# Two-layer transformer trunk: gated FFNs, windowed attention, spatial gating, split-float32r matmuls

A Trainium2 kernel in Tile, and a series of changes to it. Each change is traced through the code, then its result is given.

The kernel runs six sublayers over 256 tokens, in each layer an FFN, a mixing block with attention and spatial gating, and a second FFN. A `Stream` loads weight units into four `raw` tiles on the sync queue; ScalarE copies each into a float32r `h`, VectorE writes the remainder `lo`, and TensorE multiplies in three passes. `project` ends each sublayer with the norms and residual and starts the next sublayer's first matmuls. In `Mix.middle` the dictionary `todo` holds deferred stages, keyed by slot and half, which `pairs` runs between weight units. The framework gives pool slots at first write, frees them after a tile's last accessor, and adds every semaphore wait from the order in which the code reads and writes tiles.

## The inputs

The reference program's inputs, by name, type and shape:

~~~text
x: float32 [1, 256, 1024]
ffn1_pre_g: float32 [2, 1024]
ffn1_w1: float32 [2, 1024, 5632]
ffn1_w2: float32 [2, 2816, 1024]
ffn1_post_g: float32 [2, 1024]
mix_pre_g: float32 [2, 1024]
w_in: float32 [2, 1024, 5376]
attn_sinks: float32 [2, 16]
sgu_ln_g: float32 [2, 1024]
sgu_ln_b: float32 [2, 1024]
sgu_w: float32 [2, 8, 128, 128]
sgu_b: float32 [2, 8, 128]
w_attn_branch: float32 [2, 1024, 1024]
w_sgu_branch: float32 [2, 1024, 1024]
w_out: float32 [2, 1024, 1024]
mix_post_g: float32 [2, 1024]
ffn2_pre_g: float32 [2, 1024]
ffn2_w1: float32 [2, 1024, 5632]
ffn2_w2: float32 [2, 2816, 1024]
ffn2_post_g: float32 [2, 1024]
~~~

## The kernel

This version passes the check below.

~~~python
from contextlib import ExitStack
import concourse.bass as bass
import concourse.tile as tile
from concourse import mybir
from concourse._compat import with_exitstack
from concourse.masks import make_identity
F32 = mybir.dt.float32
F32R = mybir.dt.float32r
I32 = mybir.dt.int32
AF = mybir.ActivationFunctionType
ALU = mybir.AluOpType
PSUM = bass.MemoryType.PSUM
P = 128
D = 1024
KD = D // P
S = 256
NT = S // P
F = 2816
FC = F // P
FA = 4
DEPTH = 2
NH = 16
NKV = 2
HD = 64
G = 8
RMS_EPS = 1e-6
LN_EPS = 1e-5
MASK = -1e30
RING = 9
RAW = 4
STAG = 4
AHEAD = 7
HOLD = 4
LEAD = (9, 7, 5, 2)
LEAD_MIX = (6, 5, 4, 3)
AMONG = {1: "m8", 3: "n8"}
TURN = 1
TURN1 = 1
CUT = 128
WARM = (11, 8)
ATTEND = (27, 32, 38, 44, 50, 56)
GATING = (9, 10, 11, 12)
@with_exitstack
def trunk(ctx: ExitStack, tc: tile.TileContext, a: dict, out: bass.AP):
    nc = tc.nc
    def pool(name, bufs, **kw):
        return ctx.enter_context(tc.tile_pool(name=name, bufs=bufs, **kw))
    const = pool("const", 1)
    rawp = pool("raw", RAW)
    ring = pool("ring", RING)
    xtp = pool("xt", 1)
    m8 = pool("m8", 6)
    n8 = pool("n8", 2)
    t4 = pool("t4", 2)
    t2 = pool("t2", 6)
    kvp = pool("kv", 1)
    gp = pool("gp", 2)
    lay = pool("lay", 1)
    tiny = pool("tiny", 4)
    tiny2 = pool("tiny2", 2)
    mm = pool("mm", 8, space=PSUM)
    ctx.enter_context(tc.manual_schedule())
    ids = [0]
    def new(p, shape, tag, dt=F32, **kw):
        ids[0] += 1
        return p.tile(shape, dt, tag=tag, name=f"{tag}_{ids[0]}", **kw)
    def f(ap):
        return ap.bitcast(F32)
    def flat(ap):
        return ap.rearrange("p a b -> p (a b)")
    class Stream:
        def __init__(self):
            self.src, self.where = [], []
            self.raw, self.split = {}, {}
            self.loaded = self.ready = 0
            self.free = RING
            self.rest = None
            self.slip = False
        def add(self, src, where="ring"):
            self.src.append(src)
            self.where.append(where)
            return len(self.src) - 1
        def load(self, n):
            while self.loaded < min(n, len(self.src)):
                u = self.loaded
                self.raw[u] = new(rawp, [P, 1024], "raw")
                nc.sync.dma_start(self.raw[u], self.src[u])
                self.loaded += 1
        def upto(self, n, spare=0):
            while self.ready < min(n, len(self.src)):
                u = self.ready
                if self.where[u] == "ring":
                    if self.free <= spare:
                        return
                    self.free -= 1
                self.load(u + 1)
                if self.where[u] == "ring":
                    h, lo = new(ring, [P, 1024], "wh", F32R), new(ring, [P, 1024], "wl", F32R)
                else:
                    at = self.where[u]
                    both = new({"m8": m8, "n8": n8}[at], [P, 2, 1024], at, F32R)
                    h, lo = both[:, 0, :], both[:, 1, :]
                nc.scalar.copy(h, self.raw[u])
                self.split[u] = (h, lo)
                self.ready += 1
                self.low()
                self.rest = u
                if not self.slip:
                    self.low()
        def low(self):
            if self.rest is not None:
                u = self.rest
                self.rest = None
                h, lo = self.split[u]
                nc.vector.tensor_tensor(out=lo, in0=self.raw.pop(u), in1=f(h), op=ALU.subtract)
                self.load(u + 1 + RAW)
        def __getitem__(self, u):
            self.upto(u + 1)
            if self.rest == u:
                self.low()
            return self.split[u]
        def done(self, u):
            self.free += self.where[u] == "ring"
    st = Stream()
    def split(h, lo, src):
        nc.scalar.copy(h, src)
        nc.vector.tensor_tensor(out=lo, in0=src, in1=f(h), op=ALU.subtract)
    def halves():
        return [slice(h * 512, (h + 1) * 512) for h in range(2)]
    def square(parts, h, src):
        junk = new(t2, [P, 512], "t2")
        nc.scalar.activation(junk, src, AF.Square, accum_out=parts[:, h:h + 1])
    def rsqrt(sums):
        ys, ws = [], []
        for v, k in sums:
            y = new(tiny, [P, 1], "ry")
            nc.vector.tensor_scalar(out=y.bitcast(I32), in0=v.bitcast(I32), scalar1=-0.5,
                                    scalar2=float(0x5F3759DF + (k << 23)), op0=ALU.mult, op1=ALU.add)
            ys.append(y)
        for v, k in sums:
            w = new(tiny, [P, 1], "rw")
            nc.vector.tensor_scalar(out=w, in0=v, scalar1=-0.5 / 4.0 ** k, scalar2=None, op0=ALU.mult)
            ws.append(w)
        for _ in range(3):
            ts = []
            for y, w in zip(ys, ws):
                t = new(tiny, [P, 1], "rt")
                nc.vector.scalar_tensor_tensor(out=t, in0=y, scalar=w, in1=y, op0=ALU.mult, op1=ALU.mult)
                ts.append(t)
            for i, t in enumerate(ts):
                y = new(tiny, [P, 1], "ry")
                nc.vector.scalar_tensor_tensor(out=y, in0=t, scalar=1.5, in1=ys[i], op0=ALU.add, op1=ALU.mult)
                ys[i] = y
        return ys
    def total(parts):
        v = new(tiny, [P, 1], "rv")
        nc.vector.scalar_tensor_tensor(out=v, in0=parts[:, 0:1], scalar=D * RMS_EPS, in1=parts[:, 1:2],
                                       op0=ALU.add, op1=ALU.add)
        return v
    def bank():
        return new(mm, [P, 512], "mm")
    def transpose4(src, c0):
        ps = bank().rearrange("p (a b) -> p a b", a=4)
        for k in range(4):
            nc.tensor.transpose(ps[:, k, :], src[:, (c0 + k) * P:(c0 + k + 1) * P], ident)
        return ps
    def rows_of(t):
        return slice(t * P, (t + 1) * P)
    def gain(name, l):
        g = new(gp, [P, D], "gain")
        nc.sync.dma_start(g, a[name][l:l + 1, :].partition_broadcast(P))
        return g
    def diagonal(rs):
        n = len(rs)
        dg = new(t2, [P, n, P], "t2")
        for i, r in enumerate(rs):
            nc.vector.tensor_scalar(out=dg[:, i, :], in0=ident, scalar1=r, scalar2=None, op0=ALU.mult)
        return dg
    def spread(dg):
        n = dg.shape[1]
        ps = bank()[:, 0:n * P]
        nc.tensor.matmul(ps, ones, flat(dg), start=True, stop=True)
        rb = new(t2, [P, n, P], "t2")
        nc.scalar.copy(flat(rb), ps)
        return rb
    def bc4(ap):
        return ap.unsqueeze(1).to_broadcast([P, 4, P])
    def passes(o, sh, sl, wh, wl, which, start, stop):
        every = ((sh, wh), (sh, wl), (sl, wh))
        for i in which:
            nc.tensor.matmul(o, every[i][0], every[i][1], start=start and i == 0, stop=stop and i == 2)
    def feature_major(o, u, ah, al):
        wh, wl = st[u]
        for k in range(KD):
            ks = slice(k * P, (k + 1) * P)
            nc.tensor.matmul(o, wh[:, ks], ah[:, k, :], start=(k == 0), stop=False)
            nc.tensor.matmul(o, wh[:, ks], al[:, k, :], start=False, stop=False)
            nc.tensor.matmul(o, wl[:, ks], ah[:, k, :], start=False, stop=(k == KD - 1))
        st.done(u)
    def feature_pair(o, u, both):
        wh, wl = st[u]
        wide = [(o, wh, flat(both[:, k]), k) for k in range(KD)]
        narrow = [(o[:, 0:S], wl, both[:, k, 0, :], k) for k in range(KD)]
        todo = wide[:-1] + narrow + wide[-1:]
        for i, (out_, w, x, k) in enumerate(todo):
            nc.tensor.matmul(out_, w[:, k * P:(k + 1) * P], x, start=(i == 0), stop=(i == len(todo) - 1))
        st.done(u)
    class FirstFFN:
        def __init__(self, l, i, early=()):
            self.units = list(early)
            for u in range(len(early), 8):
                self.units.append(st.add(a[f"ffn{i}_w1"][l, u], "m8" if u < HOLD else "ring"))
            self.o = [None, None]
        def begin(self, t):
            self.o[t] = [bank(), bank()]
        def steps(self, t, xth, xtl):
            def one(half, k, which=(0, 1, 2)):
                h, lo = st[self.units[half * 4 + k // 2]]
                ws = slice(k % 2 * 512, (k % 2 + 1) * 512)
                passes(self.o[t][half], xth[:, k, rows_of(t)], xtl[:, k, rows_of(t)], h[:, ws], lo[:, ws],
                       which, k == 0, k == KD - 1)
                if t == 1 and k % 2 and 2 in which:
                    st.done(self.units[half * 4 + k // 2])
            hi = [lambda k=k: one(0, k, (0, 1)) for k in range(4)]
            lo = [lambda k=k: one(0, k, (2,)) for k in range(4)]
            rest = [lambda h=h, k=k: one(h, k, (0, 1, 2)) for h in range(2) for k in range(4 * (1 - h), KD)]
            return hi, lo, rest, one
        late = 11
        turn0 = 10
        def finish(self, t, r, hts):
            o = self.o[t]
            s = new(t2, [P, 512], "t2")
            hh = new(t2, [P, 512], "t2")
            if r is None:
                nc.scalar.activation(s, o[0], AF.Silu)
                nc.vector.tensor_tensor(out=hh, in0=s, in1=o[1], op=ALU.mult)
            else:
                nc.scalar.activation(s, o[0], AF.Silu, scale=r)
                nc.vector.scalar_tensor_tensor(out=hh, in0=o[1], scalar=r, in1=s, op0=ALU.mult, op1=ALU.mult)
            def turn():
                split(hts[0][0][:, 0:FA, rows_of(t)], hts[0][1][:, 0:FA, rows_of(t)], transpose4(hh, 0))
            return turn
    class FirstMix:
        def __init__(self, l):
            self.units = [st.add(a["w_in"][l, u], "m8" if u < HOLD else "ring") for u in range(10)]
            self.o = [None, None]
            self.kv = [None, None]
        def begin(self, t):
            self.o[t] = [bank(), bank()]
        def steps(self, t, xth, xtl):
            def one(k, which):
                h, lo = st[self.units[k]]
                for i in which:
                    for o, b in zip(self.o[t], halves()):
                        passes(o, xth[:, k, rows_of(t)], xtl[:, k, rows_of(t)], h[:, b], lo[:, b],
                               (i,), k == 0, k == KD - 1)
                if t == 1 and 2 in which:
                    st.done(self.units[k])
            def two(k):
                if k == 0:
                    self.kv[t] = bank()
                h, lo = st[self.units[8 + k // 4]]
                ws = slice(k % 4 * 256, (k % 4 + 1) * 256)
                passes(self.kv[t][:, 0:256], xth[:, k, rows_of(t)], xtl[:, k, rows_of(t)], h[:, ws], lo[:, ws],
                       (0, 1, 2), k == 0, k == KD - 1)
                if t == 1 and k % 4 == 3:
                    st.done(self.units[8 + k // 4])
            hi = [lambda k=k: one(k, (0, 1)) for k in range(4)]
            lo = [lambda k=k: one(k, (2,)) for k in range(4)]
            rest = [lambda k=k: one(k, (0, 1, 2)) for k in range(4, KD)] + [lambda k=k: two(k) for k in range(KD)]
            return hi, lo, rest
        late = 6
        turn0 = 2
        def finish(self, t, r, kv):
            vs, vv, kth, ktl, lng, lnb = kv
            sc = 1.0 if r is None else r
            o2 = self.kv[t]
            kd = new(t2, [P, NKV, 2, HD], "t2")
            ksrc = o2[:, P:2 * P].rearrange("p (g d) -> p g d", g=NKV)
            for i in range(2):
                nc.vector.tensor_scalar(out=kd[:, :, i, :], in0=ksrc, scalar1=sc, scalar2=None, op0=ALU.mult)
            for o, b in zip(self.o[t], halves()):
                nc.scalar.activation(vs[:, t, b], o, AF.Gelu, scale=sc)
            vsrc = o2[:, 0:P].rearrange("p (g d) -> p g d", g=NKV)
            nc.scalar.activation(vv[:, t, :, 0, :], vsrc, AF.Copy, scale=sc)
            nc.vector.scalar_tensor_tensor(out=vv[:, t, :, 1, :], in0=vsrc, scalar=sc,
                                           in1=f(vv[:, t, :, 0, :]), op0=ALU.mult, op1=ALU.subtract)
            def turn():
                kp = bank()[:, 0:NKV * P].rearrange("p (a b) -> p a b", a=NKV)
                for g in range(NKV):
                    nc.tensor.transpose(kp[:, g, :], kd[:, g, :, :].rearrange("p r d -> p (r d)"), ident)
                nc.scalar.copy(kth[:, :, rows_of(t)], kp)
                for r in range(2):
                    b = slice(r * HD, (r + 1) * HD)
                    nc.vector.tensor_tensor(out=ktl[r][b, :, rows_of(t)], in0=kp[b], in1=f(kth[b, :, rows_of(t)]),
                                            op=ALU.subtract)
                sums = new(tiny2, [P, 2, 6], "st")
                for h in range(2):
                    nc.vector.bn_stats(sums[:, h, :], vs[:, t, h * 512:(h + 1) * 512])
                mv = new(tiny2, [P, 2], "mv")
                nc.vector.bn_aggr(mv, sums.rearrange("p a b -> p (a b)"))
                ve = new(tiny, [P, 1], "rv")
                nc.vector.tensor_scalar(out=ve, in0=mv[:, 1:2], scalar1=LN_EPS, scalar2=None, op0=ALU.add)
                rs, = rsqrt([(ve, 0)])
                nc.vector.scalar_tensor_tensor(out=vs[:, t, :], in0=vs[:, t, :], scalar=mv[:, 0:1], in1=lng,
                                               op0=ALU.subtract, op1=ALU.mult)
                nc.vector.scalar_tensor_tensor(out=vs[:, t, :], in0=vs[:, t, :], scalar=rs, in1=lnb,
                                               op0=ALU.mult, op1=ALU.add)
            return turn
    def project(units, lhs, k_post, gpost, gpre, nxt, xt, behind=None):
        n = len(units)
        n0 = n - STAG
        o = [[bank(), bank()] for _ in range(NT)]
        def one(t, c, h, b):
            lh, ll = lhs(c)
            wh, wl = st[units[c]]
            passes(o[t][h], lh[:, rows_of(t)], ll[:, rows_of(t)], wh[:, b], wl[:, b], (0, 1, 2), c == 0, c == n - 1)
        end = units[-1] + 1
        fence = end if nxt is None else nxt.first.units[-1] + 1
        lead = LEAD if n > KD else LEAD_MIX
        for c in range(n0):
            if behind:
                behind(c, 0)
            for t in range(NT):
                for h, b in enumerate(halves()):
                    one(t, c, h, b)
            st.done(units[c])
            if behind:
                behind(c, 1)
            left = n0 - 1 - c
            st.upto(min(end + lead[left], fence) if left < len(lead) else min(units[c] + AHEAD + 1, end))
        st.low()
        parts = [new(tiny2, [P, 2], "parts") for _ in range(NT)]
        og = [new(t4, [P, D], "t4") for _ in range(NT)]
        def measure(t, h):
            square(parts[t], h, o[t][h])
        def weigh_o(t, h):
            b = halves()[h]
            nc.vector.tensor_tensor(out=og[t][:, b], in0=o[t][h], in1=gpost[:, b], op=ALU.mult)
        def add(t, h, r):
            b = halves()[h]
            nc.vector.scalar_tensor_tensor(out=xs[t][:, b], in0=og[t][:, b], scalar=r, in1=xs[t][:, b],
                                           op0=ALU.mult, op1=ALU.add)
        def weigh_x(t, h):
            b = halves()[h]
            nc.vector.tensor_tensor(out=og[t][:, b], in0=xs[t][:, b], in1=gpre[:, b], op=ALU.mult)
        def scale(t, r):
            for b in halves():
                nc.vector.tensor_scalar(out=og[t][:, b], in0=og[t][:, b], scalar1=r, scalar2=None, op0=ALU.mult)
        def head(t, between=None):
            for h in range(2):
                for c in range(n0, n):
                    if h == 1 and c == n - TURN and between:
                        between()
                    one(t, c, h, halves()[h])
                    if t == h == 1:
                        st.done(units[c])
                measure(t, h)
                if h == 0:
                    weigh_o(t, 0)
        if nxt is None:
            root = new(tiny, [P, 1], "rb")
            nc.scalar.activation(root, ones[:, 0:1], AF.Sqrt)
            head(0)
            c = new(t2, [P, 512], "t2")
            nc.scalar.copy(c, o[0][1])
            nc.gpsimd.tensor_tensor(out=og[0][:, 512:D], in0=c, in1=gpost[:, 512:D], op=ALU.mult)
            r, = rsqrt([(total(parts[0]), k_post)])
            for h, b in enumerate(halves()):
                add(0, h, r)
                nc.sync.dma_start(out[rows_of(0), b], xs[0][:, b])
            head(1)
            k = 0.25 ** k_post
            vb = new(tiny, [P, 1], "rv")
            nc.vector.tensor_scalar(out=vb, in0=parts[1][:, 0:1], scalar1=D * RMS_EPS, scalar2=k, op0=ALU.add,
                                    op1=ALU.mult)
            vw = new(tiny, [P, 1], "rw")
            nc.vector.tensor_scalar(out=vw, in0=vb, scalar1=-0.5, scalar2=None, op0=ALU.mult)
            root = new(tiny, [P, 1], "rb")
            nc.scalar.activation(root, parts[1][:, 1:2], AF.Sqrt, bias=vb, scale=k)
            w = new(tiny, [P, 1], "rw")
            nc.vector.scalar_tensor_tensor(out=w, in0=parts[1][:, 1:2], scalar=-0.5 * k, in1=vw, op0=ALU.mult,
                                           op1=ALU.add)
            c0, c1, c2 = 512, 512 + CUT, D
            c = new(t2, [P, 512 - CUT], "t2")
            nc.scalar.copy(c, o[1][1][:, CUT:])
            nc.gpsimd.tensor_tensor(out=og[1][:, c1:c2], in0=c, in1=gpost[:, c1:c2], op=ALU.mult)
            r = new(tiny, [P, 1], "ry")
            nc.vector.reciprocal(r, root)
            for i in range(2):
                v = new(tiny, [P, 1], "rt")
                nc.vector.scalar_tensor_tensor(out=v, in0=r, scalar=w, in1=r, op0=ALU.mult, op1=ALU.mult)
                if i == 0:
                    nc.vector.tensor_tensor(out=og[1][:, c0:c1], in0=o[1][1][:, 0:CUT], in1=gpost[:, c0:c1],
                                            op=ALU.mult)
                y = new(tiny, [P, 1], "ry")
                nc.vector.scalar_tensor_tensor(out=y, in0=v, scalar=1.5, in1=r, op0=ALU.add, op1=ALU.mult)
                r = y
            add(1, 0, r)
            nc.sync.dma_start(out[rows_of(1), 0:512], xs[1][:, 0:512])
            add(1, 1, r)
            nc.scalar.dma_start(out[rows_of(1), 512:D], xs[1][:, 512:D])
            return None
        xth, xtl = xt
        first = nxt.first
        def turn(t, h):
            return transpose4(og[t], h * 4)
        def quarter(t, h):
            return og[t].rearrange("p (a b) -> p a b", a=KD)[:, h * 4:h * 4 + 4, :]
        def high(t, h, ps):
            nc.scalar.copy(xth[:, h * 4:h * 4 + 4, rows_of(t)], ps)
        def low(t, h, ps):
            at = (slice(None), slice(h * 4, h * 4 + 4), rows_of(t))
            nc.vector.tensor_tensor(out=xtl[at], in0=ps, in1=f(xth[at]), op=ALU.subtract)
        head(0)
        r, = rsqrt([(total(parts[0]), k_post)])
        add(0, 0, r)
        weigh_x(0, 0)
        weigh_o(0, 1)
        add(0, 1, r)
        weigh_x(0, 1)
        ps = [None, None]
        def turn00():
            ps[0] = turn(0, 0)
            high(0, 0, ps[0])
        head(1, turn00)
        low(0, 0, ps[0])
        first.begin(0)
        hi, lo, rest = first.steps(0, xth, xtl)[:3]
        for i, s in enumerate(hi):
            if i == TURN1:
                ps[1] = turn(0, 1)
                high(0, 1, ps[1])
            s()
        for s in lo:
            s()
        r1, = rsqrt([(total(parts[1]), k_post)])
        low(0, 1, ps[1])
        nsq = [new(tiny2, [P, 2], "nsq") for _ in range(NT)]
        for h, b in enumerate(halves()):
            square(nsq[0], h, xs[0][:, b])
        add(1, 0, r1)
        square(nsq[1], 0, xs[1][:, 0:512])
        weigh_o(1, 1)
        add(1, 1, r1)
        square(nsq[1], 1, xs[1][:, 512:D])
        weigh_x(1, 0)
        weigh_x(1, 1)
        r0, rn = rsqrt([(total(nsq[0]), 5), (total(nsq[1]), 5)])
        dg = diagonal([r0])
        scale(1, rn)
        st.upto(fence)
        st.low()
        for i, s in enumerate(rest):
            if i == first.late:
                turned = [turn(1, h) for h in range(2)]
                for h in range(2):
                    high(1, h, turned[h])
                    low(1, h, turned[h])
                rb = spread(dg)
                for h in range(2):
                    nc.vector.tensor_tensor(out=quarter(0, h), in0=ps[h], in1=bc4(rb[:, 0, :]), op=ALU.mult)
            s()
        nxt.prepare()
        turn0 = first.finish(0, r0, nxt.into)
        first.begin(1)
        hi, lo, rest = first.steps(1, xth, xtl)[:3]
        for i, s in enumerate(hi + lo):
            s()
            if i % 2 == 0:
                st.upto(min(st.ready + 1, first.units[-1] + 1 + AHEAD))
        for i, s in enumerate(rest):
            if i == 0:
                for h in range(2):
                    high(0, h, quarter(0, h))
                    low(0, h, quarter(0, h))
            if i == first.turn0:
                turn0()
            s()
            if i % 2:
                st.upto(min(st.ready + 1, first.units[-1] + 1 + AHEAD))
        return first.finish(1, None, nxt.into)
    class FFN:
        def __init__(self, l, i, early=()):
            self.l, self.i = l, i
            w1, w2 = a[f"ffn{i}_w1"][l], a[f"ffn{i}_w2"][l]
            self.first = FirstFFN(l, i, early)
            n = 2 * (FC - FA)
            self.cols = [st.add(w1[8 + u]) for u in range(n)]
            self.rows = [st.add(w2[u]) for u in range(FC)]
            self.into = None
            self.pre, self.post, self.k_post = f"ffn{i}_pre_g", f"ffn{i}_post_g", 4
        def prepare(self):
            self.into = [(new(m8, [P, 8, S], "m8", F32R), new(m8, [P, 8, S], "m8", F32R))]
        def lhs(self, c):
            return self.into[c // 8][0][:, c % 8, :], self.into[c // 8][1][:, c % 8, :]
        def middle(self, xt, xth, xtl, turn1, early):
            for _ in range(2):
                self.into.append((new(m8, [P, 8, S], "m8", F32R), new(m8, [P, 8, S], "m8", F32R)))
            for c in range(FA, FC):
                o = [bank(), bank()]
                us = self.cols[(c - FA) * 2:(c - FA) * 2 + 2]
                for half in range(2):
                    feature_pair(o[half], us[half], xt)
                if c == FA + 2:
                    turn1()
                s = new(t2, [P, 512], "t2")
                y = s.rearrange("p (a b) -> p a b", a=2)
                for half in range(2):
                    nc.scalar.copy(y[:, half, :], o[half][:, S:2 * S])
                    nc.vector.tensor_tensor(out=y[:, half, :], in0=o[half][:, 0:S], in1=y[:, half, :], op=ALU.add)
                    if half == 0:
                        nc.scalar.activation(y[:, 0, :], y[:, 0, :], AF.Silu)
                nc.vector.tensor_tensor(out=y[:, 1, :], in0=y[:, 0, :], in1=y[:, 1, :], op=ALU.mult)
                st.upto(us[1] + 1 + AHEAD)
                hh, hl = self.lhs(c)
                split(hh, hl, s[:, S:2 * S])
                if c == FA + 2:
                    early()
    class Mix:
        def __init__(self, l):
            self.l = l
            w = a["w_in"][l]
            self.first = FirstMix(l)
            self.u = [st.add(w[18 + j]) for j in range(KD)]
            self.q = [st.add(w[10 + j]) for j in range(KD)]
            self.gb = [st.add(w[34 + j]) for j in range(KD)]
            self.sg = [st.add(a["w_sgu_branch"][l, j]) for j in range(KD)]
            self.ga = [st.add(w[26 + j]) for j in range(KD)]
            self.at = [st.add(a["w_attn_branch"][l, j]) for j in range(KD)]
            self.rows, self.among = [], []
            for j in range(KD):
                self.rows.append(st.add(a["w_out"][l, j]))
                if j in AMONG:
                    self.among.append(st.add(a["ffn2_w1"][l, len(self.among)], AMONG[j]))
            self.into = None
            self.pre, self.post, self.k_post = "mix_pre_g", "mix_post_g", 5
        def tables(self):
            l = self.l
            self.wt = new(lay, [P, G, P], "wt")
            nc.sync.dma_start(self.wt, a["sgu_w"][:, l])
            nc.gpsimd.affine_select(out=self.wt, in_=self.wt, compare_op=ALU.is_ge, fill=0.0, base=0,
                                    pattern=[[0, G], [1, P]], channel_multiplier=-1)
            self.sb = new(lay, [P, G, P], "sb")
            nc.sync.dma_start(self.sb, a["sgu_b"][l:l + 1].partition_broadcast(P))
        def prepare(self):
            vs = new(n8, [P, NT, D], "n8")
            vv = new(kvp, [P, NT, NKV, 2, HD], "vv", F32R)
            kth = new(kvp, [P, NKV, S], "kth", F32R)
            self.into = (vs, vv, kth, ktl, gain("sgu_ln_g", self.l), gain("sgu_ln_b", self.l))
        def lhs(self, c):
            return self.mh[:, c, :], self.ml[:, c, :]
        def gating(self, g):
            vs = self.into[0]
            ps = bank().rearrange("p (a b c) -> p a b c", a=2, b=NT)
            for i in range(2):
                for n in range(NT):
                    nc.tensor.matmul(ps[:, i, n, :], vs[:, n, (g + i) * P:(g + i + 1) * P], self.wt[:, g + i, :],
                                     start=True, stop=True)
            yield 1
            y = new(t2, [P, 2, NT, P], "t2")
            nc.vector.tensor_tensor(out=y, in0=ps, in1=self.sb[:, g:g + 2, :].unsqueeze(2).to_broadcast([P, 2, NT, P]),
                                    op=ALU.add)
            yf = y.rearrange("p a n t -> p a (n t)")
            nc.vector.tensor_tensor(out=yf, in0=yf, in1=self.ut[:, g:g + 2, :], op=ALU.mult)
            yield 1
            nc.scalar.copy(self.ysh[:, g:g + 2, :], yf)
            yield 1
            nc.vector.tensor_tensor(out=self.ysl[:, g:g + 2, :], in0=yf, in1=f(self.ysh[:, g:g + 2, :]),
                                    op=ALU.subtract)
        def attend(self, g, n, heads):
            _, vv, kth, ktl = self.into[:4]
            l, qs_, yah, yal = self.l, self.qs, self.yah, self.yal
            nh = len(heads)
            order = heads[0::2] + heads[1::2]
            nk = (n + 1) * P
            qs = rows_of(n)
            half = nh // 2
            s = [bank().rearrange("p (a b) -> p a b", a=half) for _ in range(2)]
            for i in range(half):
                for r in range(2):
                    q_ = qs_[r][:, heads[0] // 2 + i, qs]
                    nc.tensor.matmul(s[r][:, i, :], q_, kth[:, g, 0:nk], start=True, stop=False)
                    nc.tensor.matmul(s[r][:, i, :], q_, ktl[r][:, g, 0:nk], start=False, stop=True)
            yield 3
            m = new(tiny2, [P, 8], "m")
            p = new(t4, [P, nh, nk], "t4")
            mk = mask.rearrange("p a b -> p (a b)")[:, 256 - nk:]
            for i, hd in enumerate(order):
                nc.vector.tensor_tensor_reduce(out=p[:, i, :], in0=s[i // half][:, i % half, :], in1=mk, scale=1.0,
                                               scalar=sinks[:, l, hd:hd + 1], op0=ALU.add, op1=ALU.max,
                                               accum_out=m[:, i:i + 1])
            nm = new(tiny2, [P, 8], "nm")
            nc.vector.tensor_scalar(out=nm[:, :nh], in0=m[:, :nh], scalar1=-1.0, scalar2=None, op0=ALU.mult)
            sk = new(tiny2, [P, 8], "sk")
            nc.vector.tensor_tensor(
                out=sk[:, :nh].rearrange("p (r j) -> p r j", r=2),
                in0=sinks[:, l, heads[0]:heads[0] + nh].rearrange("p (j r) -> p r j", r=2),
                in1=nm[:, :nh].rearrange("p (r j) -> p r j", r=2), op=ALU.add)
            yield 1
            sm = new(tiny2, [P, 8], "sm")
            for i in range(nh):
                nc.scalar.activation(p[:, i, :], p[:, i, :], AF.Exp, bias=nm[:, i:i + 1],
                                     accum_out=sm[:, i:i + 1])
            nc.scalar.activation(sk[:, :nh], sk[:, :nh], AF.Exp)
            yield 3
            dn = new(tiny2, [P, 8], "dn")
            nc.vector.tensor_tensor(out=dn[:, :nh], in0=sm[:, :nh], in1=sk[:, :nh], op=ALU.add)
            rd = new(tiny2, [P, 8], "rd")
            nc.vector.reciprocal(rd[:, :nh], dn[:, :nh])
            nc.gpsimd.tensor_tensor(out=p, in0=p, in1=rd[:, :nh].unsqueeze(2).to_broadcast([P, nh, nk]),
                                    op=ALU.mult)
            yield 4
            parts = []
            for i0 in range(0, nh, 4):
                for c in range(n + 1):
                    ps = bank()
                    for i, hd in enumerate(range(i0, i0 + 4)):
                        nc.tensor.transpose(ps[:, i * P:(i + 1) * P], p[:, hd, c * P:(c + 1) * P], ident)
                    ph, pl = new(t2, [P, 512], "t2", F32R), new(t2, [P, 512], "t2", F32R)
                    split(ph, pl, ps)
                    parts.append((i0, c, ph, pl))
            yield 5
            outs = []
            for i0, c, ph, pl in parts:
                if c == 0:
                    o = bank()
                    outs.append((i0, o.rearrange("p (a b) -> p a b", a=4)))
                v = vv[:, c, g].rearrange("p r d -> p (r d)")
                nc.tensor.matmul(o, v, ph, start=(c == 0), stop=False)
                nc.tensor.matmul(o, v, pl, start=False, stop=(c == n))
            yield 2
            y0, y = [new(t2, [P, half, P], "t2") for _ in range(2)]
            sides = []
            for r in range(2):
                i0, o = outs[r % len(outs)]
                at = r * half - i0
                sides.append((slice(r * HD, (r + 1) * HD), slice((1 - r) * HD, (2 - r) * HD), o[:, at:at + half, :]))
            for own, other, o in sides:
                nc.scalar.copy(y0[own], o[other])
            yield 1
            for own, other, o in sides:
                nc.vector.tensor_tensor(out=y[own], in0=o[own], in1=y0[own], op=ALU.add)
            yield 1
            js = slice(heads[0] // 2, heads[0] // 2 + half)
            nc.scalar.copy(yah[:, js, qs], y)
            yield 1
            nc.vector.tensor_tensor(out=yal[:, js, qs], in0=y, in1=f(yah[:, js, qs]), op=ALU.subtract)
        def middle(self, xt, xth, xtl, turn1, early):
            todo = {}
            now = [0]
            def at(slot, fn):
                todo.setdefault(slot, []).append(fn)
            def go(gen, half):
                wait = next(gen, None)
                if wait is not None:
                    at(divmod(half + wait, 2), lambda: go(gen, half + wait))
            def pairs(units, ah, al, evac):
                for j in range(KD):
                    for fn in todo.pop((now[0], 0), ()):
                        fn()
                    if j % 2 == 0:
                        o = bank().rearrange("p (a b) -> p a b", a=2)
                    feature_major(o[:, j % 2, :], units[j], ah, al)
                    for fn in todo.pop((now[0], 1), ()):
                        fn()
                    if units is self.at:
                        st.upto(self.rows[-1] + 1, 1)
                    else:
                        st.upto(units[j] + 1 + AHEAD)
                    if j % 2:
                        half = 2 * now[0] + 3
                        at(divmod(half, 2), lambda j=j, o=o, half=half: go(evac(j - 1, o), half))
                    now[0] += 1
            self.ut = new(n8, [P, G, S], "n8")
            at((4, 0), turn1)
            at((5, 1), early)
            self.ysh, self.ysl = new(m8, [P, G, S], "m8", F32R), new(m8, [P, G, S], "m8", F32R)
            for i, slot in enumerate(GATING):
                at((slot, 0), lambda i=i, slot=slot: go(self.gating(2 * i), 2 * slot))
            def to(dst, j, o, func=AF.Copy):
                nc.scalar.activation(dst[:, j:j + 2, :], o, func)
                yield from ()
            pairs(self.u, xth, xtl, lambda j, o: to(self.ut, j, o, AF.Gelu))
            self.qs = new(m8, [P, KD, S], "m8", F32R), new(m8, [P, KD, S], "m8", F32R)
            self.yah, self.yal = new(m8, [P, KD, S], "m8", F32R), new(m8, [P, KD, S], "m8", F32R)
            def evac_q(j, o):
                js = slice(j, j + 2)
                own = [(self.qs[r], slice(r * HD, (r + 1) * HD), slice((1 - r) * HD, (2 - r) * HD)) for r in range(2)]
                for q, b, _ in own:
                    nc.scalar.mul(q[b, js, :], o[b], 0.125)
                yield 1
                for q, b, other in own:
                    nc.vector.scalar_tensor_tensor(out=q[other, js, :], in0=o[b], scalar=0.125,
                                                   in1=f(q[b, js, :]), op0=ALU.mult, op1=ALU.subtract)
            calls = []
            for g in range(NKV):
                h0 = g * 8
                calls.append((g, 0, list(range(h0, h0 + 8))))
                for i0 in range(0, 8, 4):
                    calls.append((g, 1, list(range(h0 + i0, h0 + i0 + 4))))
            for half, call in zip(ATTEND, calls):
                at(divmod(half, 2), lambda half=half, call=call: go(self.attend(*call), half))
            pairs(self.q, xth, xtl, evac_q)
            gb = new(n8, [P, KD, S], "n8")
            pairs(self.gb, xth, xtl, lambda j, o: to(gb, j, o))
            so = new(n8, [P, KD, S], "n8")
            pairs(self.sg, self.ysh, self.ysl, lambda j, o: to(so, j, o))
            ga = new(m8, [P, KD, S], "m8")
            pairs(self.ga, xth, xtl, lambda j, o: to(ga, j, o))
            def gates():
                for gt in (gb, ga):
                    for h in range(2):
                        hs = slice(h * 4, h * 4 + 4)
                        nc.scalar.activation(gt[:, hs, :], gt[:, hs, :], AF.Sigmoid)
                        if gt is gb:
                            nc.gpsimd.tensor_tensor(out=so[:, hs, :], in0=so[:, hs, :], in1=gb[:, hs, :],
                                                    op=ALU.mult)
            at((now[0], 1), gates)
            self.mh, self.ml = new(m8, [P, KD, S], "m8", F32R), new(m8, [P, KD, S], "m8", F32R)
            def merge(j, o):
                js = slice(j, j + 2)
                y = new(t2, [P, 2, S], "t2")
                nc.vector.tensor_tensor(out=y, in0=o, in1=ga[:, js, :], op=ALU.mult)
                nc.gpsimd.tensor_tensor(out=y, in0=y, in1=so[:, js, :], op=ALU.add)
                yield 2
                nc.scalar.copy(self.mh[:, js, :], y)
                yield 1
                nc.vector.tensor_tensor(out=self.ml[:, js, :], in0=y, in1=f(self.mh[:, js, :]), op=ALU.subtract)
            pairs(self.at, self.yah, self.yal, merge)
            def behind(c, part):
                for fn in todo.pop((now[0] + c, part), ()):
                    fn()
            return behind
    subs = []
    for l in range(DEPTH):
        subs += [FFN(l, 1), Mix(l)]
        subs.append(FFN(l, 2, subs[-1].among))
    ident = new(const, [P, P], "ident")
    make_identity(nc, ident)
    xs = [new(const, [P, D], f"x{t}") for t in range(NT)]
    g0 = new(const, [P, KD], "g0")
    nc.scalar.dma_start(g0, a["gain0"])
    for b in halves():
        nc.sync.dma_start(xs[0][:, b], a["x"][0:P, b])
    st.load(1)
    for b in halves():
        nc.sync.dma_start(xs[1][:, b], a["x"][P:2 * P, b])
    st.load(RAW)
    sinks = new(const, [P, DEPTH, NH], "sinks")
    ones = new(const, [P, P], "ones")
    nc.gpsimd.memset(ones, 1.0)
    mask = new(const, [P, 2, P], "mask")
    nc.gpsimd.memset(mask, 0.0)
    nc.gpsimd.affine_select(out=mask[:, 0, :], in_=mask[:, 0, :], compare_op=ALU.is_gt, fill=MASK,
                            base=0, pattern=[[1, P]], channel_multiplier=-1)
    nc.gpsimd.affine_select(out=mask[:, 1, :], in_=mask[:, 1, :], compare_op=ALU.is_ge, fill=MASK,
                            base=0, pattern=[[-1, P]], channel_multiplier=1)
    ktl = [new(const, [P, NKV, S], f"ktl{r}", F32R) for r in range(2)]
    for k in ktl:
        nc.gpsimd.memset(f(k), 0.0)
    first = subs[0].first
    xu = new(n8, [P, KD, S], "n8", F32R), new(n8, [P, KD, S], "n8", F32R)
    xg = [new(t4, [P, KD, P], "t4") for _ in range(NT)]
    def quarter0(t, h):
        return slice(None), slice(h * 4, h * 4 + 4), rows_of(t)
    def weigh(t, h, ps):
        ks = slice(h * 4, h * 4 + 4)
        nc.vector.tensor_tensor(out=xg[t][:, ks, :], in0=ps, in1=g0[:, ks].unsqueeze(2).to_broadcast([P, 4, P]),
                                op=ALU.mult)
    def high0(x, t, h):
        nc.scalar.copy(x[0][quarter0(t, h)], xg[t][:, h * 4:h * 4 + 4, :])
    def low0(x, t, h):
        nc.vector.tensor_tensor(out=x[1][quarter0(t, h)], in0=xg[t][:, h * 4:h * 4 + 4, :],
                                in1=f(x[0][quarter0(t, h)]), op=ALU.subtract)
    one = []
    for t in range(NT):
        first.begin(t)
        one.append(first.steps(t, *xu)[3])
    def units(u, tiles=range(NT)):
        for t in tiles:
            for k in range(2):
                one[t](u // 4, u % 4 * 2 + k)
    def part(u, t, which):
        for k in range(2):
            one[t](u // 4, u % 4 * 2 + k, which)
    def warm(n):
        for _ in range(n):
            nc.tensor.transpose(cold[:, 0:P], ident, ident)
    cold = bank()
    warm(WARM[0])
    ps = [transpose4(xs[0], h * 4) for h in range(2)]
    weigh(0, 0, ps[0])
    weigh(0, 1, ps[1])
    high0(xu, 0, 0)
    low0(xu, 0, 0)
    st.upto(1)
    high0(xu, 0, 1)
    low0(xu, 0, 1)
    warm(WARM[1])
    part(0, 0, (0, 2))
    ps = [transpose4(xs[1], h * 4) for h in range(2)]
    part(0, 0, (1,))
    weigh(1, 0, ps[0])
    st.upto(2)
    high0(xu, 1, 0)
    low0(xu, 1, 0)
    weigh(1, 1, ps[1])
    part(1, 0, (0, 2))
    part(0, 1, (0, 1))
    part(1, 0, (1,))
    st.upto(3)
    high0(xu, 1, 1)
    low0(xu, 1, 1)
    part(0, 1, (2,))
    part(2, 0, (0, 2))
    part(1, 1, (0, 1, 2))
    st.upto(5)
    part(2, 0, (1,))
    part(2, 1, (0, 1, 2))
    sums = []
    for t in range(NT):
        parts = new(tiny2, [P, 2], "parts")
        for h, b in enumerate(halves()):
            square(parts, h, xs[t][:, b])
        sums.append(parts)
    r01 = rsqrt([(total(parts), 5) for parts in sums])
    dg = diagonal(r01)
    st.upto(6)
    units(3)
    st.upto(8)
    units(4)
    rb = spread(dg)
    both = new(xtp, [P, KD, 2, S], "xt", F32R)
    xt = both[:, :, 0, :], both[:, :, 1, :]
    for t in range(NT):
        for h in range(2):
            ks = slice(h * 4, h * 4 + 4)
            nc.vector.tensor_tensor(out=xg[t][:, ks, :], in0=xg[t][:, ks, :], in1=bc4(rb[:, t, :]), op=ALU.mult)
            high0(xt, t, h)
            low0(xt, t, h)
        st.upto(9 + t)
        units(5 + t)
    units(7)
    st.upto(8 + AHEAD)
    subs[0].prepare()
    turns = [first.finish(t, r01[t], subs[0].into) for t in range(NT)]
    st.slip = True
    def turn1():
        for turn in turns:
            turn()
    for i, sub in enumerate(subs):
        last = i == len(subs) - 1
        nxt = None if last else subs[i + 1]
        gains = []
        def early():
            gains.append(gain(sub.post, i // 3))
            if not last:
                gains.append(gain(nxt.pre, (i + 1) // 3))
            if i == 0:
                nc.sync.dma_start(sinks, a["attn_sinks"].unsqueeze(0).partition_broadcast(P))
            if isinstance(nxt, Mix):
                nxt.tables()
        behind = sub.middle(both, *xt, turn1, early)
        turn1 = project(sub.rows, sub.lhs, sub.k_post, gains[0], None if last else gains[1], nxt, xt, behind)
def kernel(**inputs):
    import numpy as np
    import concourse.bacc as bacc
    from concourse.bass_utils import run_bass_kernel_spmd
    L = DEPTH
    src = {k: np.asarray(v) for k, v in inputs.items()}
    def cols(w):
        n = w.shape[2] // P
        return w.reshape(L, KD, P, n, P).transpose(0, 3, 2, 1, 4).reshape(L, n, P, KD * P)
    def rows(w, k):
        n = w.shape[2]
        m = w.shape[1] // P // k
        return w.reshape(L, m, k, P, n).transpose(0, 1, 3, 2, 4).reshape(L, m, P, k * n)
    arrays = {"x": src["x"].reshape(S, D)}
    for i in (1, 2):
        w1 = src[f"ffn{i}_w1"]
        g, u = w1[:, :, :F], w1[:, :, F:]
        na = FA * P
        b = np.stack([cols(g[:, :, na:]), cols(u[:, :, na:])], axis=2)
        arrays[f"ffn{i}_w1"] = np.concatenate(
            [rows(g[:, :, :na], 2), rows(u[:, :, :na], 2), b.reshape(L, -1, P, KD * P)], axis=1)
        arrays[f"ffn{i}_w2"] = src[f"ffn{i}_w2"].reshape(L, FC, P, D)
        for s in ("pre_g", "post_g"):
            arrays[f"ffn{i}_{s}"] = src[f"ffn{i}_{s}"]
    q, k, v, u, vs, ga, gb = np.split(src["w_in"], np.cumsum([1024, 128, 128, 1024, 1024, 1024]), axis=2)
    arrays["w_in"] = np.concatenate(
        [rows(vs, 1), rows(np.concatenate([v, k], axis=2), 4), cols(q), cols(u), cols(ga), cols(gb)], axis=1)
    arrays["w_attn_branch"] = cols(src["w_attn_branch"])
    arrays["w_sgu_branch"] = cols(src["w_sgu_branch"])
    arrays["w_out"] = rows(src["w_out"], 1)
    arrays["mix_pre_g"], arrays["mix_post_g"] = src["mix_pre_g"], src["mix_post_g"]
    arrays["attn_sinks"] = src["attn_sinks"]
    for s in ("sgu_ln_g", "sgu_ln_b"):
        arrays[s] = src[s]
    arrays["gain0"] = src["ffn1_pre_g"][0].reshape(KD, P).T
    arrays["sgu_w"] = src["sgu_w"].transpose(3, 0, 1, 2)
    arrays["sgu_b"] = src["sgu_b"]
    arrays = {f"in_{n}": np.ascontiguousarray(x) for n, x in arrays.items()}
    nc = bacc.Bacc("TRN2", target_bir_lowering=False, num_devices=1, dynamic_dma_scratch_size=256)
    args = {n[3:]: nc.dram_tensor(n, x.shape, F32, kind="ExternalInput").ap() for n, x in arrays.items()}
    out = nc.dram_tensor("out", (S, D), F32, kind="ExternalOutput").ap()
    with tile.TileContext(nc) as tc:
        trunk(tc, args, out)
    r = run_bass_kernel_spmd(nc, [arrays], core_ids=[0])
    return r.results[0]["out"].reshape(1, S, D)
~~~

## The check

Each version is built for the chip and then run in the instruction-level simulator with its race detector on. The run must end, and the outputs must be finite and agree with the reference within bounds. A version can fail by a data race (a PSUM bank conflict among them), a semaphore race, a deadlock, NaN or inf, wrong values, a read of memory that it has not written, or a refusal by the build. The simulator fills memory that was never written with NaN and refuses most reads of bytes that still belong to an earlier tile. Tile gives a tile its slot at its first write; tiles of one tag take their slots in the order in which the code first writes them, while other ready work may be reordered; a deadlock over slots is found when the kernel is built.

## Change 1, to the kernel above

~~~diff
--- before.py
+++ after.py
@@ -75,7 +75,6 @@
             self.loaded = self.ready = 0
             self.free = RING
             self.rest = None
-            self.slip = False
         def add(self, src, where="ring"):
             self.src.append(src)
             self.where.append(where)
@@ -105,8 +104,6 @@
                 self.ready += 1
                 self.low()
                 self.rest = u
-                if not self.slip:
-                    self.low()
         def low(self):
             if self.rest is not None:
                 u = self.rest
@@ -226,7 +223,6 @@
             rest = [lambda h=h, k=k: one(h, k, (0, 1, 2)) for h in range(2) for k in range(4 * (1 - h), KD)]
             return hi, lo, rest, one
         late = 11
-        turn0 = 10
         def finish(self, t, r, hts):
             o = self.o[t]
             s = new(t2, [P, 512], "t2")
@@ -270,7 +266,6 @@
             rest = [lambda k=k: one(k, (0, 1, 2)) for k in range(4, KD)] + [lambda k=k: two(k) for k in range(KD)]
             return hi, lo, rest
         late = 6
-        turn0 = 2
         def finish(self, t, r, kv):
             vs, vv, kth, ktl, lng, lnb = kv
             sc = 1.0 if r is None else r
@@ -329,7 +324,6 @@
                 behind(c, 1)
             left = n0 - 1 - c
             st.upto(min(end + lead[left], fence) if left < len(lead) else min(units[c] + AHEAD + 1, end))
-        st.low()
         parts = [new(tiny2, [P, 2], "parts") for _ in range(NT)]
         og = [new(t4, [P, D], "t4") for _ in range(NT)]
         def measure(t, h):
@@ -450,7 +444,6 @@
         dg = diagonal([r0])
         scale(1, rn)
         st.upto(fence)
-        st.low()
         for i, s in enumerate(rest):
             if i == first.late:
                 turned = [turn(1, h) for h in range(2)]
@@ -465,16 +458,14 @@
         turn0 = first.finish(0, r0, nxt.into)
         first.begin(1)
         hi, lo, rest = first.steps(1, xth, xtl)[:3]
-        for i, s in enumerate(hi + lo):
+        for s in hi + lo:
             s()
-            if i % 2 == 0:
-                st.upto(min(st.ready + 1, first.units[-1] + 1 + AHEAD))
         for i, s in enumerate(rest):
             if i == 0:
                 for h in range(2):
                     high(0, h, quarter(0, h))
                     low(0, h, quarter(0, h))
-            if i == first.turn0:
+            if i == 10:
                 turn0()
             s()
             if i % 2:
@@ -845,7 +836,6 @@
     st.upto(8 + AHEAD)
     subs[0].prepare()
     turns = [first.finish(t, r01[t], subs[0].into) for t in range(NT)]
-    st.slip = True
     def turn1():
         for turn in turns:
             turn()
~~~

The change removes the `slip` flag, so the `lo` subtraction of a `Stream` unit is always deferred; it also drops two `st.low()` calls and the `st.upto` calls in the `hi + lo` loop, and runs `turn0` at step 10 for both kinds. Two things are to be checked: whether each unit's `lo` is written before a matmul reads it, and whether `kd` keeps its `t2` slot until `turn0` reads it.

`feature_major`, `feature_pair` and each `one` and `two` take their weights from `st[u]`. `__getitem__` runs `self.upto(u + 1)` and then `if self.rest == u:` calls `self.low()`. A unit that is no longer `rest` was finished by an earlier `st[u]` or was displaced in `upto`, where `self.low()` stands before `self.rest = u`. On both paths VectorE's subtraction precedes the matmul in the code, and the matmul waits for it. While unit u is deferred, `raw` holds u to u+3, four tiles in four slots; `self.load(u + 1 + RAW)` asks for u+4 after the subtraction that frees u.

`finish(0, ...)` writes `kd` on VectorE, and the transposes in `turn` read it. `rest` has 4 + 8 = 12 steps in both classes, so step 10 is reached. Before it come two banks from `begin(1)`, eight `hi + lo` steps, ten `rest` steps, `high` and `low` into `xth` and `xtl`, and stream tiles. A slot is freed only after its last accessor, so `kd` keeps one of the six `t2` slots. The next `kd` comes from `finish(1, ...)`, after `turn0`, and `middle` reads `kth` and `ktl` after `project` returns.

Verdict: it passes the check.

Result: the version passed the check.

## Change 2, on top of change 1

~~~diff
--- before.py
+++ after.py
@@ -38,7 +38,7 @@
 TURN1 = 1
 CUT = 128
 WARM = (11, 8)
-ATTEND = (27, 32, 38, 44, 50, 56)
+ATTEND = (13, 16, 19, 22, 25, 28)
 GATING = (9, 10, 11, 12)
 @with_exitstack
 def trunk(ctx: ExitStack, tc: tile.TileContext, a: dict, out: bass.AP):
~~~

The change replaces the six `ATTEND` values with smaller ones, which the unchanged code still divides by two to obtain a slot and a half. Two things are to be checked: whether `self.qs` exists and holds both halves of a call's heads before `attend` reads them, and whether the `t2`, `t4` and `mm` tiles of overlapping `attend` calls can all obtain slots.

`middle` registers the calls after `pairs(self.u, ...)`, when `now[0]` is 8. 13 becomes (6, 1), already passed, so the first call is never popped. 16 becomes (8, 0), where the scores read columns 0 and 1 of `self.qs`; `evac_q` first writes them at (10, 1). Both faults need a run; the build meets the slots first.

`attend` writes `p` at h+3 and transposes it at h+11. The calls at 16 and 19 hold both `t4` slots, so the reduces of the call at 22, at half 25, wait for transposes at half 27. Under `tc.manual_schedule()` VectorE keeps code order, and its queue is strict FIFO (the Trainium skill, "PSUM — Partial Sum Buffer").

At half 27 the first transpose group takes the eighth bank. The other seven are two `s` each of the calls at 22 and 25, the q pairs 2–3 and 4–5, and the fourth `gating` bank. All eight are freed by the stuck reduces or by VectorE work behind them, as is the next `raw` load. The second group gets no bank, `p` stays held, and the circle closes.

Verdict: it deadlocks.

Result: the version deadlocked.

~~~text
DeadlockException: Deadlock detected!
Tile t4_543_2835 (needed by I-2836, InstCustomDveAnt from kernel.py::581) is waiting for a slot of tag 't4' of pool 't4' (bufs=2); all of that tag's slots are held by t4_510_2645, t4_528_2736.
Tile raw_549_2858 (needed by I-2859, InstDMACopy from kernel.py::86) is waiting for a slot of tag 'raw' of pool 'raw' (bufs=4); all of that tag's slots are held by raw_505_2603, raw_516_2661, raw_523_2710, raw_537_2791.
Tile mm_556_2911 (needed by I-2912, InstMatmult from kernel.py::610) is waiting for a slot of tag 'mm' of pool 'mm' (bufs=8); all of that tag's slots are held by mm_519_2675, mm_525_2717, mm_526_2718, mm_538_2793, mm_539_2799, mm_540_2824, mm_541_2825, mm_553_2902.
If the tiles on a line above must be live at the same time, raise bufs= for their tag or give some of them another tag.
[cut]
~~~

## Change 3, on top of change 1

~~~diff
--- before.py
+++ after.py
@@ -74,7 +74,6 @@
             self.raw, self.split = {}, {}
             self.loaded = self.ready = 0
             self.free = RING
-            self.rest = None
         def add(self, src, where="ring"):
             self.src.append(src)
             self.where.append(where)
@@ -99,22 +98,14 @@
                     at = self.where[u]
                     both = new({"m8": m8, "n8": n8}[at], [P, 2, 1024], at, F32R)
                     h, lo = both[:, 0, :], both[:, 1, :]
-                nc.scalar.copy(h, self.raw[u])
+                raw = self.raw.pop(u)
+                nc.scalar.copy(h, raw)
+                nc.vector.tensor_tensor(out=lo, in0=raw, in1=f(h), op=ALU.subtract)
                 self.split[u] = (h, lo)
                 self.ready += 1
-                self.low()
-                self.rest = u
-        def low(self):
-            if self.rest is not None:
-                u = self.rest
-                self.rest = None
-                h, lo = self.split[u]
-                nc.vector.tensor_tensor(out=lo, in0=self.raw.pop(u), in1=f(h), op=ALU.subtract)
                 self.load(u + 1 + RAW)
         def __getitem__(self, u):
             self.upto(u + 1)
-            if self.rest == u:
-                self.low()
             return self.split[u]
         def done(self, u):
             self.free += self.where[u] == "ring"
~~~

The change removes `rest` and `low` from `Stream`, so `upto` issues the copy to `h`, the subtraction to `lo` and the next load together for each unit. Two things are to be checked: whether a `raw` slot is reloaded only after both of its readers, and whether the earlier `lo` write never waits for a `wl` slot whose release depends on later VectorE work.

`upto` pops `raw`, issues ScalarE's copy into `h`, then VectorE's subtraction into `lo`, and only then `self.load(u + 1 + RAW)`. Units u to u+3 occupy the four `raw` slots at that point. The load makes the tile of unit u+4, whose DMA is its first write and needs the slot of u. That slot is released after both readers, and both stand earlier in the code. The reload therefore follows the copy and the subtraction.

A ring unit passes `if self.free <= spare:` and lowers `free` before its `wh` and `wl` tiles are made. `free` starts at `RING`, 9, and rises only in `done`, which the code calls after a unit's last matmul. With u counted, at most nine ring units are open, so the `wl` slot that `lo` of u needs belongs to a unit whose matmuls are already issued. Those matmuls read weights whose copy and subtraction are earlier still, so the wait points backwards in the code. For an `m8` or `n8` unit, `lo` is `both[:, 1, :]`, in the slot that the copy to `h` has already taken. No circular wait forms.

Verdict: it passes the check.

Result: the version passed the check.

## Change 4, on top of change 1

~~~diff
--- before.py
+++ after.py
@@ -38,7 +38,7 @@
 TURN1 = 1
 CUT = 128
 WARM = (11, 8)
-ATTEND = (27, 32, 38, 44, 50, 56)
+ATTEND = (13, 16, 19, 22, 25, 28)
 GATING = (9, 10, 11, 12)
 @with_exitstack
 def trunk(ctx: ExitStack, tc: tile.TileContext, a: dict, out: bass.AP):
@@ -603,10 +603,11 @@
                                     op=ALU.mult)
             yield 4
             parts = []
-            for i0 in range(0, nh, 4):
+            for i0 in range(0, half, 2):
+                four = (i0, i0 + 1, half + i0, half + i0 + 1)
                 for c in range(n + 1):
                     ps = bank()
-                    for i, hd in enumerate(range(i0, i0 + 4)):
+                    for i, hd in enumerate(four):
                         nc.tensor.transpose(ps[:, i * P:(i + 1) * P], p[:, hd, c * P:(c + 1) * P], ident)
                     ph, pl = new(t2, [P, 512], "t2", F32R), new(t2, [P, 512], "t2", F32R)
                     split(ph, pl, ps)
@@ -622,16 +623,13 @@
                 nc.tensor.matmul(o, v, pl, start=False, stop=(c == n))
             yield 2
             y0, y = [new(t2, [P, half, P], "t2") for _ in range(2)]
-            sides = []
-            for r in range(2):
-                i0, o = outs[r % len(outs)]
-                at = r * half - i0
-                sides.append((slice(r * HD, (r + 1) * HD), slice((1 - r) * HD, (2 - r) * HD), o[:, at:at + half, :]))
-            for own, other, o in sides:
-                nc.scalar.copy(y0[own], o[other])
+            sides = [(slice(r * HD, (r + 1) * HD), slice((1 - r) * HD, (2 - r) * HD), slice(2 * r, 2 * r + 2),
+                      slice(i0, i0 + 2), o) for i0, o in outs for r in range(2)]
+            for own, other, rs, js, o in sides:
+                nc.scalar.copy(y0[own, js], o[other, rs, :])
             yield 1
-            for own, other, o in sides:
-                nc.vector.tensor_tensor(out=y[own], in0=o[own], in1=y0[own], op=ALU.add)
+            for own, other, rs, js, o in sides:
+                nc.vector.tensor_tensor(out=y[own, js], in0=o[own, rs, :], in1=y0[own, js], op=ALU.add)
             yield 1
             js = slice(heads[0] // 2, heads[0] // 2 + half)
             nc.scalar.copy(yah[:, js, qs], y)
@@ -690,8 +688,8 @@
                 calls.append((g, 0, list(range(h0, h0 + 8))))
                 for i0 in range(0, 8, 4):
                     calls.append((g, 1, list(range(h0 + i0, h0 + i0 + 4))))
-            for half, call in zip(ATTEND, calls):
-                at(divmod(half, 2), lambda half=half, call=call: go(self.attend(*call), half))
+            for slot, call in zip(ATTEND, calls):
+                at((slot, 0), lambda slot=slot, call=call: go(self.attend(*call), 2 * slot))
             pairs(self.q, xth, xtl, evac_q)
             gb = new(n8, [P, KD, S], "n8")
             pairs(self.gb, xth, xtl, lambda j, o: to(gb, j, o))
~~~

The change rewrites `ATTEND` as whole slots, starts each `attend` in the first half of its slot, and groups transposed heads as two from each half of `p`. Two things are to be checked: whether `o`'s columns under the grouping `four` match the `rs` and `js` slices that fill `y`, and whether both partition halves of `self.qs` for a call's heads are written before its score matmuls.

`p` follows `order = heads[0::2] + heads[1::2]`: indices below `half` are even heads, the others odd. `four` puts two even heads in columns 0 and 1 of `o` and two odd ones in 2 and 3. `slice(2 * r, 2 * r + 2)` picks them by `r`, and `slice(i0, i0 + 2)` places them. With eight heads, `i0` is 0 and 2 and fills four columns of `y`; with four heads, 0 fills two. This place holds.

The first call now starts at (13, 0) and reads columns 0 to 3 of `self.qs` on all 128 partitions. Pair 2–3 ends in slot 11, so half 2·11+3 = 25 puts `nc.scalar.mul` at (12, 1), and `yield 1` puts VectorE's write of `q[other, js, :]` at (13, 0).

That list runs in order of registration. `attend` entered it before `pairs(self.q, ...)` began; `evac_q` entered at (12, 1). The score matmul thus reads partitions 64 to 127 of columns 2 and 3 of `self.qs[0]` before their first write. Those `m8` bytes still belong to the slot's earlier tile, and the simulator refuses the read; a chip would use stale numbers.

Verdict: it reads memory that it has not written, or goes out of bounds.

Result: the version read memory that it had not written, or went out of bounds.

~~~text
RuntimeError: Attempt to read data for sbuf tensor m8_496_2559 (id: 432) accessed memory that's potentially conflicting with
  - m8_104_453 (line 66, id: 99)
~~~

## Change 5, to the kernel above

~~~diff
--- before.py
+++ after.py
@@ -450,7 +450,6 @@
         dg = diagonal([r0])
         scale(1, rn)
         st.upto(fence)
-        st.low()
         for i, s in enumerate(rest):
             if i == first.late:
                 turned = [turn(1, h) for h in range(2)]
@@ -465,16 +464,14 @@
         turn0 = first.finish(0, r0, nxt.into)
         first.begin(1)
         hi, lo, rest = first.steps(1, xth, xtl)[:3]
-        for i, s in enumerate(hi + lo):
+        for s in hi + lo:
             s()
-            if i % 2 == 0:
-                st.upto(min(st.ready + 1, first.units[-1] + 1 + AHEAD))
         for i, s in enumerate(rest):
             if i == 0:
                 for h in range(2):
                     high(0, h, quarter(0, h))
                     low(0, h, quarter(0, h))
-            if i == first.turn0:
+            if i == 10:
                 turn0()
             s()
             if i % 2:
~~~

The change drops the `st.low()` after `st.upto(fence)`, stops calling `st.upto` in the `hi + lo` loop, and runs `turn0` at step 10 of `rest` for both kinds of sublayer. Two things are to be checked: whether the deferred `lo` of the last unit split is written before its matmul, and whether `turn0` still runs before anything reads the tiles it writes.

If it splits any unit, `st.upto(fence)` leaves `rest` at the last one, with `slip` set. `fence` is `nxt.first.units[-1] + 1`, so that unit is one of the first stage's. Its readers, `one` in `FirstFFN` and `one` or `two` in `FirstMix`, run `h, lo = st[...]` before their matmuls. `__getitem__` sees `self.rest == u` and calls `self.low()` before it returns the pair, so the subtraction stands before the matmul. After the silent `hi + lo` loop, units beyond the fence are split by `upto` or by `__getitem__` itself, under the same test.

`rest` holds four steps and then eight in both classes, 12 in all, so index 10 is reached once and `turn0()` runs. For an FFN it writes blocks 0 to 3 of `hts[0]`, which `lhs` reads in the following `project`. For a mixing block it writes `kth`, `ktl` and `vs`, which `attend` and `gating` read in `middle`. The main loop calls `middle` after this `project` has returned. Until step 10, `hh` or `kd` keeps its `t2` slot, since the transposes are its last accessors.

Verdict: it passes the check.

Result: the version passed the check.

## Change 6, to the kernel above

~~~diff
--- before.py
+++ after.py
@@ -27,7 +27,7 @@
 LN_EPS = 1e-5
 MASK = -1e30
 RING = 9
-RAW = 4
+HOMES = 13
 STAG = 4
 AHEAD = 7
 HOLD = 4
@@ -46,7 +46,7 @@
     def pool(name, bufs, **kw):
         return ctx.enter_context(tc.tile_pool(name=name, bufs=bufs, **kw))
     const = pool("const", 1)
-    rawp = pool("raw", RAW)
+    rawp = pool("raw", HOMES)
     ring = pool("ring", RING)
     xtp = pool("xt", 1)
     m8 = pool("m8", 6)
@@ -74,6 +74,7 @@
             self.raw, self.split = {}, {}
             self.loaded = self.ready = 0
             self.free = RING
+            self.homes = HOMES
             self.rest = None
             self.slip = False
         def add(self, src, where="ring"):
@@ -81,10 +82,11 @@
             self.where.append(where)
             return len(self.src) - 1
         def load(self, n):
-            while self.loaded < min(n, len(self.src)):
+            while self.loaded < min(n, len(self.src)) and self.homes:
                 u = self.loaded
-                self.raw[u] = new(rawp, [P, 1024], "raw")
-                nc.sync.dma_start(self.raw[u], self.src[u])
+                self.homes -= 1
+                self.raw[u] = new(rawp, [P, 1024], "raw", F32R)
+                nc.sync.dma_start(self.raw[u], self.src[u].bitcast(F32R))
                 self.loaded += 1
         def upto(self, n, spare=0):
             while self.ready < min(n, len(self.src)):
@@ -95,12 +97,12 @@
                     self.free -= 1
                 self.load(u + 1)
                 if self.where[u] == "ring":
-                    h, lo = new(ring, [P, 1024], "wh", F32R), new(ring, [P, 1024], "wl", F32R)
+                    h, lo = new(ring, [P, 1024], "wh", F32R), self.raw[u]
                 else:
                     at = self.where[u]
                     both = new({"m8": m8, "n8": n8}[at], [P, 2, 1024], at, F32R)
                     h, lo = both[:, 0, :], both[:, 1, :]
-                nc.scalar.copy(h, self.raw[u])
+                nc.scalar.copy(h, f(self.raw[u]))
                 self.split[u] = (h, lo)
                 self.ready += 1
                 self.low()
@@ -112,15 +114,21 @@
                 u = self.rest
                 self.rest = None
                 h, lo = self.split[u]
-                nc.vector.tensor_tensor(out=lo, in0=self.raw.pop(u), in1=f(h), op=ALU.subtract)
-                self.load(u + 1 + RAW)
+                nc.vector.tensor_tensor(out=lo, in0=f(self.raw.pop(u)), in1=f(h), op=ALU.subtract)
+                if self.where[u] != "ring":
+                    self.release()
+        def release(self):
+            self.homes += 1
+            self.load(len(self.src))
         def __getitem__(self, u):
             self.upto(u + 1)
             if self.rest == u:
                 self.low()
             return self.split[u]
         def done(self, u):
-            self.free += self.where[u] == "ring"
+            if self.where[u] == "ring":
+                self.free += 1
+                self.release()
     st = Stream()
     def split(h, lo, src):
         nc.scalar.copy(h, src)
@@ -224,6 +232,11 @@
             hi = [lambda k=k: one(0, k, (0, 1)) for k in range(4)]
             lo = [lambda k=k: one(0, k, (2,)) for k in range(4)]
             rest = [lambda h=h, k=k: one(h, k, (0, 1, 2)) for h in range(2) for k in range(4 * (1 - h), KD)]
+            def both():
+                one(0, 5, (0, 1))
+                for k in (4, 5):
+                    one(0, k, (2,))
+            rest[0:2] = [lambda: one(0, 4, (0, 1)), both]
             return hi, lo, rest, one
         late = 11
         turn0 = 10
@@ -290,20 +303,23 @@
                 for g in range(NKV):
                     nc.tensor.transpose(kp[:, g, :], kd[:, g, :, :].rearrange("p r d -> p (r d)"), ident)
                 nc.scalar.copy(kth[:, :, rows_of(t)], kp)
+                sums = new(tiny2, [P, 2, 6], "st")
+                for h in range(2):
+                    nc.vector.bn_stats(sums[:, h, :], vs[:, t, h * 512:(h + 1) * 512])
+                yield 1
                 for r in range(2):
                     b = slice(r * HD, (r + 1) * HD)
                     nc.vector.tensor_tensor(out=ktl[r][b, :, rows_of(t)], in0=kp[b], in1=f(kth[b, :, rows_of(t)]),
                                             op=ALU.subtract)
-                sums = new(tiny2, [P, 2, 6], "st")
-                for h in range(2):
-                    nc.vector.bn_stats(sums[:, h, :], vs[:, t, h * 512:(h + 1) * 512])
                 mv = new(tiny2, [P, 2], "mv")
                 nc.vector.bn_aggr(mv, sums.rearrange("p a b -> p (a b)"))
                 ve = new(tiny, [P, 1], "rv")
                 nc.vector.tensor_scalar(out=ve, in0=mv[:, 1:2], scalar1=LN_EPS, scalar2=None, op0=ALU.add)
                 rs, = rsqrt([(ve, 0)])
+                yield 1
                 nc.vector.scalar_tensor_tensor(out=vs[:, t, :], in0=vs[:, t, :], scalar=mv[:, 0:1], in1=lng,
                                                op0=ALU.subtract, op1=ALU.mult)
+                yield 1
                 nc.vector.scalar_tensor_tensor(out=vs[:, t, :], in0=vs[:, t, :], scalar=rs, in1=lnb,
                                                op0=ALU.mult, op1=ALU.add)
             return turn
@@ -362,9 +378,7 @@
             root = new(tiny, [P, 1], "rb")
             nc.scalar.activation(root, ones[:, 0:1], AF.Sqrt)
             head(0)
-            c = new(t2, [P, 512], "t2")
-            nc.scalar.copy(c, o[0][1])
-            nc.gpsimd.tensor_tensor(out=og[0][:, 512:D], in0=c, in1=gpost[:, 512:D], op=ALU.mult)
+            weigh_o(0, 1)
             r, = rsqrt([(total(parts[0]), k_post)])
             for h, b in enumerate(halves()):
                 add(0, h, r)
@@ -746,7 +760,7 @@
     st.load(1)
     for b in halves():
         nc.sync.dma_start(xs[1][:, b], a["x"][P:2 * P, b])
-    st.load(RAW)
+    st.load(HOMES)
     sinks = new(const, [P, DEPTH, NH], "sinks")
     ones = new(const, [P, P], "ones")
     nc.gpsimd.memset(ones, 1.0)
~~~

The change keeps each ring unit's `lo` in its `raw` tile, counts those tiles with `homes`, splits `turn` in `FirstMix.finish` with yields, reorders two `FirstFFN` steps and uses `weigh_o` in the tail. Two things are to be checked: whether a unit's `raw` tile is loaded before `upto` indexes it, and whether every statement of `turn` runs before `kth`, `ktl` and `vs` are read.

Thirteen `homes` serve the units. A split ring unit keeps its home until `done`, and `free` allows nine; one deferred `m8` or `n8` unit can keep another. Ten are the most that split units hold, and `release` refills each returned home in unit order, so unit u is in `raw` when `upto` indexes it. This place holds.

The new `yield 1` lines make `turn` in `FirstMix.finish` a generator function. `project` calls `turn0()` and `middle` runs `turn1` as `fn()`; each call only creates a generator. The body never executes, so `kth` is left unwritten for `attend`. That is a second fault, but it belongs to the mixing block, which is traced later.

`load` now makes `raw` in `F32R` and issues `nc.sync.dma_start(self.raw[u], self.src[u].bitcast(F32R))`. The Trainium skill ("DMA: Bandwidth & Descriptors") states that a float32r source is read as float32, so a float32r destination always casts, and that only GpSimd may issue a casting DMA. The sync queue may not. `st.load(1)`, before any sublayer is traced, issues the first such DMA, and the build refuses it.

Verdict: the build refuses it.

Result: the version was refused by the build.

~~~text
ValueError: only gpsimd can initiate dmas that cast (dtypes that differ, or float32r to float32r), but attempted to cast in_=AP(tensor=DRamTensorHandle(name='in_ffn1_w1', shape=VecI64([2, 44, 128, 1024]), dtype=dt.float32r, base_partition=0, manual_sbuf_range=None, manual_base_name=None, donated_from=None), offset=0, ap=[[1024, 128], [1, 1024]], const_val=None, runtime_checks=(), dep_tracking_offset=None) to out=AP(tensor=Tile(name='raw_5_110', shape=VecI64([128, 1024]), dtype=dt.float32r, base_partition=0, manual_sbuf_range=None, manual_base_name=None, donated_from=None), offset=0, ap=[[1024, 128], [1, 1024]], const_val=None, runtime_checks=(), dep_tracking_offset=None)
  line 922, in kernel: trunk(tc, args, out)
  line 760, in trunk: st.load(1)
  line 89, in load: nc.sync.dma_start(self.raw[u], self.src[u].bitcast(F32R))
~~~

## Change 7, on top of change 1

~~~diff
--- before.py
+++ after.py
@@ -573,7 +573,7 @@
                     q_ = qs_[r][:, heads[0] // 2 + i, qs]
                     nc.tensor.matmul(s[r][:, i, :], q_, kth[:, g, 0:nk], start=True, stop=False)
                     nc.tensor.matmul(s[r][:, i, :], q_, ktl[r][:, g, 0:nk], start=False, stop=True)
-            yield 3
+            yield 2
             m = new(tiny2, [P, 8], "m")
             p = new(t4, [P, nh, nk], "t4")
             mk = mask.rearrange("p a b -> p (a b)")[:, 256 - nk:]
@@ -588,13 +588,12 @@
                 out=sk[:, :nh].rearrange("p (r j) -> p r j", r=2),
                 in0=sinks[:, l, heads[0]:heads[0] + nh].rearrange("p (j r) -> p r j", r=2),
                 in1=nm[:, :nh].rearrange("p (r j) -> p r j", r=2), op=ALU.add)
-            yield 1
             sm = new(tiny2, [P, 8], "sm")
             for i in range(nh):
                 nc.scalar.activation(p[:, i, :], p[:, i, :], AF.Exp, bias=nm[:, i:i + 1],
                                      accum_out=sm[:, i:i + 1])
             nc.scalar.activation(sk[:, :nh], sk[:, :nh], AF.Exp)
-            yield 3
+            yield 2
             dn = new(tiny2, [P, 8], "dn")
             nc.vector.tensor_tensor(out=dn[:, :nh], in0=sm[:, :nh], in1=sk[:, :nh], op=ALU.add)
             rd = new(tiny2, [P, 8], "rd")
~~~

The change shortens two waits in `attend` from three halves to two and removes the yield between the maxima and the exponentials, so later stages are issued earlier. Two things are to be checked: whether the `t2` tiles of overlapping `attend` calls can obtain slots without a circular wait, and whether the scores in `s` and the bias `nm` are complete before their readers use them.

`attend` now transposes at h+8, runs the value matmuls at h+13, writes `y0` at h+15 and `y` at h+16, and last reads `y` at h+18. Each call makes four `ph` and `pl` tiles. For starts 27 and 32, half 40 holds the first call's value matmuls, registered at 35, and then the second's transposes, registered at 36, so four tiles are freed first. At 43 the second call's four with the first's `y0` and `y` fill six `t2` slots. At 45 that `y` and those four see their last reads; the third call transposes at 46. Later starts are 6 apart: 51 frees before 52 writes. Every release stands earlier in the code, so no circle forms.

Each block of `s` gets a `start=True` matmul followed by its `stop=True` partner. A later block's start clears bits, not data (the Trainium skill, "PSUM — Partial Sum Buffer"), so finished blocks stay. VectorE's reduces, at h+2, follow these writes and wait for them. VectorE writes `nm` before ScalarE's `Exp` takes it as `bias`; with the yield gone, that dependency still gives the wait.

Verdict: it passes the check.

Result: the version passed the check.
